# Two-layer transformer: stick-breaking attention, FFN, differential attention, routed experts

A Trainium2 kernel in raw Bass, and a series of changes to it. Each change is traced through the code, then its result is given.

The kernel runs two attention layers over 16 meta tokens and 256 sequence tokens, with a dense feed-forward after the first and eight routed experts after the second. Weights arrive by DMA in chunks into three `raw` slots; the scalar engine copies each into a high float32r part `wh`, the vector engine subtracts to form the low part `wl`, and the tensor engine sums the products in PSUM. Each engine has its own program in one block, and named semaphores such as `wh_ready`, `wl_ready` and `w_used` order the engines, while `step` on the vector engine waits for its own instruction to complete. The expert part loops over units of 128 tokens, eight experts plus up to three overflow units, whose number is worked out on the vector engine. The buffers of `layer0`, `feed_forward`, `layer1` and `experts` are allocated in turn by `phase` over the same SBUF bytes.

## The inputs

The reference program's inputs, by name, type and shape:

~~~text
x: float32 [1, 256, 1024]
meta_tokens: float32 [16, 1024]
norm_gains: float32 [2, 2, 1024]
sb_w_qkv: float32 [1, 1024, 3072]
sb_w_o: float32 [1, 1024, 1024]
diff_w_qkv: float32 [1, 1024, 3072]
diff_w_o: float32 [1, 1024, 1024]
diff_subln: float32 [1, 128]
diff_lambda_q1: float32 [1, 64]
diff_lambda_k1: float32 [1, 64]
diff_lambda_q2: float32 [1, 64]
diff_lambda_k2: float32 [1, 64]
ffn_w_gate: float32 [1, 1024, 2816]
ffn_w_up: float32 [1, 1024, 2816]
ffn_w_down: float32 [1, 2816, 1024]
moe_router: float32 [1, 1024, 8]
moe_w_gate: float32 [1, 8, 1024, 3584]
moe_w_up: float32 [1, 8, 1024, 3584]
moe_w_down: float32 [1, 8, 3584, 1024]
final_norm: float32 [1024]
~~~

## The kernel

This version passes the check below. Parts that the changes do not touch are left out, as marked.

~~~python
import math
from contextlib import ExitStack
import numpy as np
import concourse.bass as bass
from concourse import mybir
F32 = mybir.dt.float32
F32R = mybir.dt.float32r
I32 = mybir.dt.int32
ALU = mybir.AluOpType
ACT = mybir.ActivationFunctionType
AX_X = mybir.AxisListType.X
P = 128
D = 1024
KD = D // P
META = 16
SEQ = 256
L = META + SEQ
HD = 64
SB_HEADS = D // HD
DIFF_HEADS = D // (2 * HD)
FF = 2816
NF = FF // P
E = 8
FE = 3584
EPS = 1e-6
LAMBDA_INIT = 0.8 - 0.6 * math.exp(-0.3)
SCALE = HD ** -0.5
MASKED = -1e30
CHUNK = 4096
WIDE = CHUNK // KD
HALF = WIDE // P * P
QT = SEQ // P
BANK = 512
KT0 = (0, 0, L)
KT1 = (P, L, L - P)
KT2 = (2 * P, 2 * L - P, L - 2 * P)
KEY_TILES = (KT0, KT1, KT2)
SCW = KT2[1] + KT2[2]
C_SB_QKV = 0
C_SB_O = 6
C_UP = 8
N_UP = -(-FF // WIDE)
C_DOWN = C_UP + 2 * N_UP
N_DOWN = -(-NF // 4)
C_D_QKV = C_DOWN + N_DOWN
C_D_O = C_D_QKV + 6
C_MOE = C_D_O + 2
FC = FE // WIDE
CPU = 3 * FC
MAX_UNITS = E + 3
LOG_EXP = "natural_log_exp_and_others"
SILU = "silu_and_others"
def up_tiles(i):
    return min(4, NF - 4 * i)
def constants():
    r = np.arange(P)
    ident = np.eye(P, dtype=np.float32)
    from_here = (r[:, None] >= r[None, :]).astype(np.float32)
    ones = np.ones((P, P), np.float32)
    before = (r[:, None] < r[None, :]).astype(np.float32)
    keep = np.zeros((P, SCW), np.float32)
    for first, col, width in KEY_TILES:
        key = first + r[:, None]
        query = first + np.arange(width)[None, :]
        keep[:, col:col + width] = key < query
    neg_keep = -keep
    strict_bias = np.where(keep > 0, np.float32(0), np.float32(MASKED)).astype(np.float32)
    causal_bias = np.zeros((P, L), np.float32)
# ... lines 69 to 83 left out
    }
def build(nc, x, meta, gains, sb_qkv, sb_o, d_qkv, d_o, subln, lq1, lk1, lq2, lk2,
          ffn_gate, ffn_up, ffn_down, router, moe_gate, moe_up, moe_down, final_norm,
          c_base, c_neg_keep, c_bias, c_diff, c_route, out):
    ctx = ExitStack()
    with ctx:
        def sb(name, shape, dt=F32, where=ctx):
            return where.enter_context(nc.sbuf_tensor(name, shape, dt))
        def sem(name):
            return ctx.enter_context(nc.semaphore(name))
        ps = ctx.enter_context(nc.psum_tensor("ps", [P, 8, BANK], F32))
        raw = sb("raw", [P, 3, CHUNK])
        wh = sb("wh", [P, 2, CHUNK], F32R)
        wl = sb("wl", [P, 2, CHUNK], F32R)
        hT = sb("hT", [P, KD, L])
        xn = sb("xn", [P, KD * L])
        base = sb("base", [P, 3 * P])
        ident, from_here, ones = (base[:, i * P:(i + 1) * P] for i in range(3))
        rs = sb("rs", [P, L])
        var = sb("var", [P, L])
        rsT = sb("rsT", [P, 3])
        vecs = sb("vecs", [P, 48])
        eps = sb("eps", [P, 1])
        small = sb("small", [P, 16])
        neg_lam = sb("neg_lam", [P, 1])
        gsub = sb("gsub", [P, 1])
        xn3 = xn[:].rearrange("p (k t) -> p k t", t=L)
        nd = DIFF_HEADS * SEQ
        def phase(make):
            with ExitStack() as own:
                return make(own)
        def parts(own):
            return (sb("xh", [P, KD * L + P - META], F32R, where=own),
                    sb("xl", [P, KD * L + P - META], F32R, where=own))
        def heads0(own):
            return {"soft": sb("soft", [P, 2, SCW], where=own), "keepers": sb("keepers", [P, 3, SCW], where=own),
                    "att": sb("att", [P, 2, SCW], where=own), "bias": sb("bias", [P, SCW], where=own)}
        def heads1(own):
            return {"probs": sb("probs", [P, 2, 4, L], where=own), "wT": sb("wT", [P, 2, 3 * P + SEQ], where=own),
                    "sq": sb("head_sq", [P, 2, SEQ], where=own), "o": sb("head_o", [P, 2, SEQ], where=own)}
        def layer0(own):
            return {"q": sb("q0", [P, KD, L], where=own), "k": sb("k0", [P, KD * L + P - META], where=own),
                    "v": sb("v0", [P, 3, D], where=own),
                    "oh": sb("oh0", [P, KD * L], F32R, where=own), "ol": sb("ol0", [P, KD * L], F32R, where=own),
                    "neg_keep": sb("neg_keep", [P, SCW], where=own), "vec_rows": sb("vec_rows", [48, P], where=own)}
        def feed_forward(own):
            return {"ah": sb("ah", [P, NF, L], F32R, where=own), "al": sb("al", [P, NF, L], F32R, where=own)}
        def layer1(own):
            return {"q": sb("q1", [P, nd], where=own), "k": sb("k1", [P, KD * L], where=own),
                    "v": sb("v1", [P, 3, D], where=own),
                    "oh": sb("oh1", [P, nd], F32R, where=own), "ol": sb("ol1", [P, nd], F32R, where=own),
                    "con": sb("con", [P, L + P + 2 * L], where=own), "stat": sb("stat", [P, 2, 16], where=own)}
        def experts(own):
            b = {}
            for name, shape in (("tok", [P, QT, D]), ("acc", [P, QT, D]), ("pick", [P, QT, P]), ("pay", [P, QT, P]),
                                ("payT", [P, SEQ]), ("sil", [P, BANK]), ("act", [P, BANK]), ("y", [P, D]),
                                ("rcon", [P, 2 * P + 2 * E]), ("wr", [P, KD, E]), ("r", [P, 10, QT, E]),
                                ("one", [P, 8, QT]), ("pos", [P, QT, 12]), ("gate", [P, QT, 12]),
                                ("over", [P, 20, E]), ("unit_f", [P, 16])):
                b[name] = sb(name, shape, where=own)
            for name, width in (("gh", KD * P), ("gl", KD * P), ("eah", BANK), ("eal", BANK)):
                b[name] = sb(name, [P, width], F32R, where=own)
            b["unit_i"] = sb("unit_i", [1, 16], I32, where=own)
            return b
        xh, xl = phase(parts)
        h0, h1 = phase(heads0), phase(heads1)
        sq3 = phase(lambda own: sb("sq3", [P, KD, L], where=own))
        sb("overlay", [P, 2 * (KD * L + P - META)])
        b0, bf, b1, bm = phase(layer0), phase(feed_forward), phase(layer1), phase(experts)
        tokens_in, vec_rows = b0["v"], b0["vec_rows"]
        raw_landed = [sem(f"raw_landed{i}") for i in range(3)]
        wh_ready, wl_ready = sem("wh_ready"), sem("wl_ready")
        wh_used, w_used = sem("wh_used"), sem("w_used")
        base_in, keep_in, bias_in = sem("base_in"), sem("keep_in"), sem("bias_in")
        diff_in, route_in = sem("diff_in"), sem("route_in")
        x_in, vec_in, gain_in, rows_zero, stores = sem("x_in"), sem("vec_in"), sem("gain_in"), sem("rows_zero"), sem("stores")
        pads, turned, turned_act, turned_dve = sem("pads"), sem("turned"), sem("turned_act"), sem("turned_dve")
        vec_turned, vec_ev, lam_sum, lam_exp = sem("vec_turned"), sem("vec_ev"), sem("lam_sum"), sem("lam_exp")
        dve_step, act_step = sem("dve_step"), sem("act_step")
# ... lines 163 to 183 left out
        pay_ready, payT_done, payT_ev = sem("pay_ready"), sem("payT_done"), sem("payT_ev")
        y0_ev, y1_ev, sc_done, acc_done = sem("y0_ev"), sem("y1_ev"), sem("sc_done"), sem("acc_done")
        fin_sq, fin_root, fin_ready = sem("fin_sq"), sem("fin_root"), sem("fin_ready")
        def cols(w, i):
            return w[:, WIDE * i:min(WIDE * (i + 1), w.shape[1])].rearrange("(k p) n -> p k n", p=P)
        def rows(w, i):
            return w[WIDE * i:min(WIDE * (i + 1), w.shape[0]), :].rearrange("(k p) n -> p k n", p=P)
# ... lines 191 to 204 left out
        def raw_f(w):
            return w.bitcast(F32)
        def await_tile(eng, done, before, c, m, tiles):
            if m == tiles - 1:
                eng.wait_ge(w_used, c + 1)
            else:
                eng.wait_ge(done, before + m + 1)
        def tile_signal(ins, done, m, tiles):
            ins.then_inc(w_used if m == tiles - 1 else done, 1)
        block = ctx.enter_context(nc.Block())
        @block.sync
        def _(sp):
# ... lines 217 to 225 left out
            def load_unit(u, e):
                for j, (kind, i) in enumerate(unit_chunks):
                    slot = (C_MOE + j) % 3
                    sp.wait_ge(wl_ready, u * CPU + C_MOE + j - 2)
                    w = weights_of[kind]
                    if kind == "d":
                        src = w[bass.ds(e * FE + WIDE * i, WIDE), :]
                    else:
                        src = w[bass.ds(e * D, D), WIDE * i:WIDE * (i + 1)]
                    src = src.rearrange("(k p) n -> p k n", p=P)
                    dst = raw[:, slot, :].rearrange("p (k n) -> p k n", n=src.shape[2])
                    sp.dma_start(dst, src).then_inc(raw_landed[slot], 16)
# ... lines 238 to 269 left out
        def _(act):
            def split_high(c):
                act.wait_ge(raw_landed[c % 3], 16 * (c // 3 + 1))
                if c >= 2:
                    act.wait_ge(wh_used, c - 1)
                    act.wait_ge(wl_ready, c - 1)
                n = size[c]
                act.copy(wh[:, c % 2, 0:n], raw[:, c % 3, 0:n]).then_inc(wh_ready, 1)
            def a_step(ins):
                act_steps[0] += 1
                ins.then_inc(act_step, 1)
                act.wait_ge(act_step, act_steps[0])
            act_steps = [0]
            def gained_high(n, k):
                act.activation(xh[:, k * L:(k + 1) * L], hT[:, k, :], ACT.Identity,
                               scale=vecs[:, n * KD + k:n * KD + k + 1]).then_inc(xh_ready, 1)
            def square(n, k):
                act.activation(sq3[:, k, :] if n == 3 else xn3[:, k, :], hT[:, k, :], ACT.Square).then_inc(squared, 1)
            def root(n):
                act.wait_ge(summed, n + 1)
                a_step(act.activation(var[:], ps[:, 7, 0:L], ACT.Identity, bias=eps[:, 0:1], scale=1.0 / D))
                a_step(act.activation(rs[:], var[:], ACT.Ln))
                act.activation(rs[:], rs[:], ACT.Exp, scale=-0.5).then_inc(rooted, 1)
            def turn_root(n):
                act.wait_ge(rs_turned, n)
                for t in range(3 if n < 3 else 2):
                    w = META if (n, t) == (1, 2) else P
                    ins = act.copy(rsT[0:w, t:t + 1], ps[0:w, 6, 32 * t:32 * t + 1])
                ins.then_inc(rsT_ready, 1)
                act.wait_ge(rsT_ready, n)
# ... lines 300 to 325 left out
            for c in range(4, 6):
                for t in range(3):
                    vi = 3 * (c - 4) + t
                    await_tile(act, v_done, 2 * (c - 4), c, t, 3)
                    act.mul(b0["v"][:, t, (c - 4) * BANK:(c - 3) * BANK], ps[:, 4 + vi % 4, :],
                            rsT[:, t:t + 1]).then_inc(v_ev, 1)
                split_high(c + 2)
            for n in range(SB_HEADS + 4):
                if n < SB_HEADS:
                    a = h0["soft"][:, n % 2, :]
                    act.wait_ge(score_done, n + 1)
                    if n >= 2:
                        act.wait_ge(keep_ready, n - 1)
                    act.activation(a, ps[:, n % 4, 0:SCW], ACT.Abs).then_inc(abs_done, 1)
                    act.wait_ge(abs_done, 2 * n + 1)
                    act.activation(a, a, ACT.Exp, scale=-1.0).then_inc(abs_done, 1)
# ... lines 342 to 353 left out
            def residual_tile(n, k):
                act.wait_ge(residual, KD * (n - 1) + k + 1)
                gained_high(n, k)
                square(n, k)
# ... lines 358 to 382 left out
            for c in range(4, 6):
                for t in range(3):
                    vi = 3 * (c - 4) + t
                    await_tile(act, v_done, 4 + 2 * (c - 4), C_D_QKV + c, t, 3)
                    act.mul(b1["v"][:, t, (c - 4) * BANK:(c - 3) * BANK], ps[:, vi % 4, :],
                            rsT[:, t:t + 1]).then_inc(v_ev, 1)
                split_high(C_D_QKV + c + 2)
            for n in range(DIFF_HEADS + 4):
# ... lines 391 to 428 left out
            def unit_split(u, j):
                slot = (C_MOE + j) % 3
                act.wait_ge(raw_landed[slot], u * (16 * FC) + 16 * ((C_MOE + j) // 3 + 1))
                free = C_MOE + j - (1 if j else 0)
                act.wait_ge(wh_used, u * CPU + free)
                act.wait_ge(wl_ready, u * CPU + free)
                act.copy(wh[:, j % 2, :], raw[:, slot, :]).then_inc(wh_ready, 1)
            unit_split(0, 0)
            turn_root(3)
            for n in range(4):
                act.wait_ge(back_done, n + 1)
                act.mul(bm["tok"][:, n // 2, n % 2 * BANK:(n % 2 + 1) * BANK], ps[:, 1 + n, :],
                        rsT[:, n // 2:n // 2 + 1]).then_inc(back_ev, 1)
            act.wait_ge(gap_ready, 1)
            act.activation(bm["one"][:, 5, :], bm["one"][:, 4, :], ACT.Exp).then_inc(gap_exp, 1)
            for n in range(4, 8):
                act.wait_ge(back_done, n + 1)
                act.copy(bm["acc"][:, n % 4 // 2, n % 2 * BANK:(n % 2 + 1) * BANK], ps[:, 1 + n % 4, :]).then_inc(back_ev, 1)
            act.preload_act_table_set(SILU)
            unit_split(0, 1)
            def gathered_high():
                for h in range(2):
                    s = slice(h * BANK, (h + 1) * BANK)
                    act.copy(bm["gh"][:, s], ps[:, 5 + h, :]).then_inc(gh_ready, 1)
            act.wait_ge(gathered, 1)
# ... lines 454 to 456 left out
            with act.Fori(0, units) as u:
                def turned_high(i):
                    act.wait_ge(eT_done, u * FC + i + 1)
                    act.copy(bm["eah"][:], ps[:, 4, :]).then_inc(eah_ready, 1)
# ... lines 461 to 463 left out
                for j, (kind, i) in enumerate(unit_chunks):
                    if j + 2 < CPU:
                        unit_split(u, j + 2)
                    if kind == "g":
                        act.wait_ge(w_used, u * CPU + C_MOE + j + 1)
                        if i:
                            act.wait_ge(eprod_ready, u * FC + i)
# ... lines 471 to 473 left out
                    if kind == "d" and i + 1 < FC:
# ... lines 475 to 478 left out
                        if i + 1 == FC - 1:
                            act.wait_ge(gathered, u + 2)
                            gathered_high()
                act.wait_ge(w_used, u * CPU + C_MOE + CPU)
                act.copy(bm["y"][:, 0:BANK], ps[:, 2, :]).then_inc(y0_ev, 1)
            for t in range(QT):
                act.wait_ge(acc_done, units * 4 + 1)
                act.activation(bm["tok"][:, t, :], bm["acc"][:, t, :], ACT.Square,
                               accum_out=small[:, 4 + t:5 + t]).then_inc(fin_sq, 1)
            act.wait_ge(fin_sq, QT)
            act.activation(small[:, 6:8], small[:, 4:6], ACT.Sqrt, bias=eps[:, 0:1], scale=1.0 / D).then_inc(fin_root, 1)
        @block.vector
        def _(dve):
            steps = [0]
            def step(ins):
                steps[0] += 1
                ins.then_inc(dve_step, 1)
                dve.wait_ge(dve_step, steps[0])
            def split_low(c):
                dve.wait_ge(wh_ready, c + 1)
                if c >= 2:
                    dve.wait_ge(w_used, c - 1)
                n = size[c]
                dve.tensor_tensor(wl[:, c % 2, 0:n], raw[:, c % 3, 0:n], raw_f(wh[:, c % 2, 0:n]),
                                  ALU.subtract).then_inc(wl_ready, 1)
            def gained_low(n, k):
                dve.wait_ge(xh_ready, KD * n + k + 1)
                s = slice(k * L, (k + 1) * L)
                dve.scalar_tensor_tensor(out=xl[:, s], in0=hT[:, k, :], scalar=vecs[:, n * KD + k:n * KD + k + 1],
                                         in1=raw_f(xh[:, s]), op0=ALU.mult, op1=ALU.subtract).then_inc(xl_ready, 1)
            def polish(n):
                dve.wait_ge(rooted, n + 1)
                step(dve.scalar_tensor_tensor(out=var[:], in0=var[:], scalar=-0.5, in1=rs[:], op0=ALU.mult, op1=ALU.mult))
                step(dve.tensor_tensor(var[:], var[:], rs[:], ALU.mult))
                dve.scalar_tensor_tensor(out=rs[:], in0=var[:], scalar=1.5, in1=rs[:], op0=ALU.add,
                                         op1=ALU.mult).then_inc(rs_ready, 1)
                dve.wait_ge(rs_ready, n + 1)
            def feed_low(f):
                dve.wait_ge(ah_ready, f + 1)
                dve.tensor_tensor(bf["al"][:, f, :], xn3[:, f % 8, :], raw_f(bf["ah"][:, f, :]),
                                  ALU.subtract).then_inc(al_ready, 1)
            def add_tile(n, bank, first):
                dve.tensor_tensor(hT[:, n, first:L], hT[:, n, first:L], ps[:, bank, 0:L - first], ALU.add).then_inc(residual, 1)
            step(dve.memset(vec_rows[:], 0.0))
            dve.nop().then_inc(rows_zero, 1)
            dve.memset(eps[:], EPS).then_inc(pads, 1)
            dve.memset(rsT[:], 1.0).then_inc(pads, 1)
            dve.memset(raw_f(xh[:, KD * L:]), 0.0).then_inc(pads, 1)
            dve.memset(raw_f(xl[:, KD * L:]), 0.0).then_inc(pads, 1)
            dve.memset(b0["k"][:, KD * L:], 0.0).then_inc(pads, 1)
            for n in (1, 4):
                dve.wait_ge(turned, n + 1)
                src = ps[:, n, :].rearrange("p (k t) -> p k t", t=P)
                dve.tensor_copy(hT[:, 4 * (n // 3):4 * (n // 3) + 4, P:2 * P], src).then_inc(turned_dve, 1)
            dve.wait_ge(turned_dve, 2)
            dve.wait_ge(vec_ev, 1)
            for k in range(KD):
                gained_low(0, k)
            split_low(0)
            dve.tensor_tensor(small[:, 0:1], vecs[:, 33:34], vecs[:, 34:35], ALU.mult)
            step(dve.tensor_tensor(small[:, 1:2], vecs[:, 35:36], vecs[:, 36:37], ALU.mult))
            dve.tensor_scalar(gsub[:], vecs[:, 32:33], 1.0 - LAMBDA_INIT, None, ALU.mult).then_inc(lam_sum_in, 1)
            split_low(1)
            polish(0)
            dve.wait_ge(lam_exp, 1)
# ... lines 544 to 559 left out
            for n in range(SB_HEADS + 4):
                m = n - 2
                if 0 <= m < SB_HEADS:
                    dve.wait_ge(soft_done, m + 1)
                    if m >= 2:
                        dve.wait_ge(pv_done, m - 1)
                    dve.tensor_tensor(h0["att"][:, m % 2, :], ps[:, m % 4, 0:SCW], strict_bias,
                                      ALU.add).then_inc(expo_ready, 1)
                if n < SB_HEADS:
                    a = h0["soft"][:, n % 2, :]
                    dve.wait_ge(log_done, n + 1)
                    step(dve.scalar_tensor_tensor(out=a, in0=ps[:, n % 4, 0:SCW], scalar=0.0, in1=a,
                                                  op0=ALU.max, op1=ALU.add))
                    if n >= 3:
                        dve.wait_ge(soft_done, n - 2)
# ... lines 575 to 623 left out
            def rotate(tt):
                q = tt < KD
                w, first = (SEQ, META) if q else (L, 0)
                dst = b1["q"][:, tt * SEQ:(tt + 1) * SEQ] if q else b1["k"][:, (tt - KD) * L:(tt - KD + 1) * L]
                src = xn3[:, tt % 8, 0:w]
                dve.wait_ge(swap_done, tt + 1)
                dve.tensor_tensor(dst, ps[:, 4 + tt % 2, 0:w], sin[:, first:L], ALU.mult)
                step(dve.tensor_tensor(src, src, cos[:, first:L], ALU.mult))
                dve.tensor_tensor(dst, dst, src, ALU.add).then_inc(rope_done, 1)
            for c in range(6):
                for m in range(4 if c < 4 else 0):
# ... lines 635 to 648 left out
            for n in range(DIFF_HEADS + 5):
                if n < DIFF_HEADS:
# ... lines 651 to 653 left out
                    for comp in range(2):
                        dve.wait_ge(ds_done, 2 * n + comp + 1)
                        for t in range(2):
                            j, c0, w = 2 * t + comp, t * (P + META), P + META if t == 0 else L
                            ins = dve.tensor_tensor_reduce(
                                h1["probs"][:, n % 2, j, 0:w], ps[:, (2 * n + comp) % 4, c0:c0 + w],
                                causal[:, L - w:L], 1.0, -3e38, ALU.add, ALU.max, st[:, j:j + 1])
                        ins.then_inc(ds_free, 1)
                    dve.wait_ge(ds_free, 2 * n + 2)
                    dve.tensor_scalar(st[:, 4:8], st[:, 0:4], -1.0, None, ALU.mult).then_inc(max_ready, 1)
                m = n - 1
                if 0 <= m < DIFF_HEADS:
# ... lines 666 to 669 left out
                    for t in range(2):
# ... lines 671 to 673 left out
                        dve.scalar_tensor_tensor(out=p1, in0=p2, scalar=st[:, 12 + t:13 + t], in1=p1,
                                                 op0=ALU.mult, op1=ALU.add).then_inc(mix_ready, 1)
                m = n - 2
                if 0 <= m < DIFF_HEADS:
# ... lines 678 to 695 left out
            def unit_split(u, j):
                slot = (C_MOE + j) % 3
                dve.wait_ge(wh_ready, u * CPU + C_MOE + j + 1)
                dve.wait_ge(w_used, u * CPU + C_MOE + j - (1 if j else 0))
                dve.tensor_tensor(wl[:, j % 2, :], raw[:, slot, :], raw_f(wh[:, j % 2, :]), ALU.subtract).then_inc(wl_ready, 1)
            r, one, over, unit_f = bm["r"], bm["one"], bm["over"], bm["unit_f"]
            lg, key, top1, lg2, key2, top2, sel, gat, posp, posm = (r[:, i] for i in range(10))
            m1, m2, gap, eg, g1, g2 = one[:, 0], one[:, 1], one[:, 4], one[:, 5], one[:, 6], one[:, 7]
            dve.wait_ge(route_in, 32)
            before, slots, desc = bm["rcon"][:, 0:P], bm["rcon"][:, P:2 * P], bm["rcon"][:, 2 * P:2 * P + E]
            dve.memset(bm["pos"][:], 0.0)
            dve.memset(bm["gate"][:], 0.0)
            dve.wait_ge(logit_done, 1)
            step(dve.tensor_copy(lg, ps[:, 0, 0:QT * E].rearrange("p (t e) -> p t e", e=E)))
            def best(src, key, top, m, km):
                step(dve.tensor_reduce(m, src, AX_X, ALU.max))
                for t in range(QT):
                    ins = dve.scalar_tensor_tensor(out=key[:, t], in0=src[:, t], scalar=m[:, t:t + 1], in1=desc,
                                                   op0=ALU.is_equal, op1=ALU.mult)
                step(ins)
                step(dve.tensor_reduce(km, key, AX_X, ALU.max))
                for t in range(QT):
                    ins = dve.tensor_scalar(top[:, t], key[:, t], km[:, t:t + 1], None, ALU.is_equal)
                step(ins)
            best(lg, key, top1, m1, one[:, 2])
            step(dve.scalar_tensor_tensor(out=lg2, in0=top1, scalar=-3e38, in1=lg, op0=ALU.mult, op1=ALU.add))
            best(lg2, key2, top2, m2, one[:, 3])
            dve.tensor_tensor(sel, top1, top2, ALU.add).then_inc(sel_ready, 1)
            step(dve.tensor_tensor(gap, m2, m1, ALU.subtract))
            dve.wait_ge(rsT_ready, 3)
            dve.tensor_tensor(gap, gap, rsT[:, 0:QT], ALU.mult).then_inc(gap_ready, 1)
            unit_split(0, 0)
            dve.wait_ge(gap_exp, 1)
            step(dve.tensor_scalar(g1, eg, 1.0, None, ALU.add))
            step(dve.reciprocal(g1, g1))
            step(dve.tensor_tensor(g2, eg, g1, ALU.mult))
# ... lines 732 to 734 left out
            for t in range(QT):
                ins = dve.scalar_tensor_tensor(out=bm["gate"][:, t, 0:E], in0=top2[:, t], scalar=g2[:, t:t + 1],
                                               in1=gat[:, t], op0=ALU.mult, op1=ALU.add)
            step(ins)
            dve.wait_ge(pos_done, 1)
            step(dve.scalar_tensor_tensor(out=bm["pos"][:, :, 0:E],
                                          in0=ps[:, 7, 0:QT * E].rearrange("p (t e) -> p t e", e=E), scalar=1.0,
                                          in1=sel, op0=ALU.add, op1=ALU.mult))
            posp = bm["pos"][:, :, 0:E]
            def pick(u):
                for t in range(QT):
                    ins = dve.tensor_scalar(bm["pick"][:, t, :], slots, bm["pos"][:, t, bass.ds(u, 1)], None, ALU.is_equal)
                ins.then_inc(pick_ready, 1)
            pick(0)
            numbers = bm["rcon"][:, 2 * P + E:2 * P + 2 * E]
            more = over[:, 0]
            dve.tensor_scalar(posm, posp, float(P), None, ALU.subtract)
            dve.memset(unit_f[:], 0.0)
            step(dve.tensor_scalar(more, ps[:, 7, QT * E:(QT + 1) * E], P + 0.5, None, ALU.is_gt))
            step(dve.tensor_tensor_scan(over[:, 1], more, more, 0.0, ALU.bypass, ALU.add))
            step(dve.tensor_tensor(over[:, 1], over[:, 1], more, ALU.mult))
            for j in range(MAX_UNITS - E):
                ins = dve.tensor_scalar(over[:, 2 + j], over[:, 1], float(j + 1), None, ALU.is_equal)
            step(ins)
            for j in range(MAX_UNITS - E):
                dve.tensor_tensor_reduce(over[:, 5 + 5 * j], over[:, 2 + j], numbers, 1.0, 0.0, ALU.mult, ALU.add,
                                         unit_f[:, E + j:E + j + 1])
                for t in range(QT):
                    dve.tensor_tensor_reduce(over[:, 6 + 5 * j + 2 * t], over[:, 2 + j], posm[:, t], 1.0, 0.0, ALU.mult, ALU.add,
                                             bm["pos"][:, t, E + j:E + j + 1])
                    dve.tensor_tensor_reduce(over[:, 7 + 5 * j + 2 * t], over[:, 2 + j], bm["gate"][:, t, 0:E], 1.0, 0.0, ALU.mult,
                                             ALU.add, bm["gate"][:, t, E + j:E + j + 1])
            step(dve.tensor_reduce(unit_f[:, 15:16], more, AX_X, ALU.add))
            step(dve.tensor_scalar(unit_f[:, 15:16], unit_f[:, 15:16], float(E), None, ALU.add))
            dve.tensor_copy(bm["unit_i"][:], unit_f[0:1, :]).then_inc(routed, 1)
            def gathered_low(k):
                for h in range(2):
                    s = slice(h * BANK, (h + 1) * BANK)
                    dve.wait_ge(gh_ready, k * 2 + h - 1)
                    dve.tensor_tensor(bm["gl"][:, s], ps[:, 5 + h, :], raw_f(bm["gh"][:, s]), ALU.subtract).then_inc(gl_ready, 1)
            gathered_low(1)
            unit_split(0, 1)
            dve.wait_ge(routed, 1)
            units = dve.value_load(bm["unit_i"][0:1, 15:16], min_val=E, max_val=MAX_UNITS)
            dve.wait_ge(back_ev, 8)
            dve.nop().then_inc(acc_done, 1)
            with dve.Fori(0, units) as u:
                def turned_low(i):
                    dve.wait_ge(eah_ready, u * FC + i + 1)
                    dve.tensor_tensor(bm["eal"][:], ps[:, 4, :], raw_f(bm["eah"][:]), ALU.subtract).then_inc(eal_ready, 1)
                with dve.If(u > 0):
                    unit_split(u, 0)
                    unit_split(u, 1)
                for j, (kind, i) in enumerate(unit_chunks):
                    if kind == "u":
                        dve.wait_ge(esil_ready, u * FC + i + 1)
                        dve.wait_ge(w_used, u * CPU + C_MOE + j + 1)
                        if i:
                            dve.wait_ge(eT_done, u * FC + i)
                        dve.tensor_tensor(bm["act"][:], bm["sil"][:], ps[:, 1, :], ALU.mult).then_inc(eprod_ready, 1)
                    if j + 2 < CPU:
                        unit_split(u, j + 2)
                    if (kind, i) == ("u", 0):
                        turned_low(0)
                    if kind == "d" and i + 1 < FC:
                        turned_low(i + 1)
                        if i == 1:
                            for t in range(QT):
                                ins = dve.tensor_scalar(bm["pay"][:, t, :], slots, bm["pos"][:, t, bass.ds(u, 1)],
                                                        bm["gate"][:, t, bass.ds(u, 1)], ALU.is_equal, ALU.mult)
                            ins.then_inc(pay_ready, 1)
                        if i == 4:
                            dve.wait_ge(gathered, u + 1)
                            pick(u + 1)
                        if i + 1 == FC - 1:
                            gathered_low(u + 2)
                dve.wait_ge(w_used, u * CPU + C_MOE + CPU)
                dve.tensor_copy(bm["y"][:, BANK:D], ps[:, 3, :]).then_inc(y1_ev, 1)
                for n in range(4):
                    dve.wait_ge(sc_done, u * 4 + n + 1)
                    a = bm["acc"][:, n // 2, n % 2 * BANK:(n % 2 + 1) * BANK]
                    dve.tensor_tensor(a, a, ps[:, (7, 4, 5, 6)[n], :], ALU.add).then_inc(acc_done, 1)
            dve.wait_ge(gain_in, 16)
            dve.wait_ge(fin_root, 1)
            dve.reciprocal(small[:, 8:10], small[:, 6:8]).then_inc(fin_rec, 1)
            dve.wait_ge(fin_rec, 1)
            for t in range(QT):
                dve.scalar_tensor_tensor(out=bm["tok"][:, t, :], in0=bm["acc"][:, t, :], scalar=small[:, 8 + t:9 + t],
                                         in1=xn[:, 0:D], op0=ALU.mult, op1=ALU.mult).then_inc(fin_ready, 1)
        @block.tensor
        def _(pe):
# ... lines 826 to 854 left out
            def norm_sum(n):
                src = sq3 if n == 3 else xn3
                for k in range(KD):
                    pe.wait_ge(squared, KD * n + k + 1)
                    ins = pe.matmul(ps[:, 7, 0:L], ones, src[:, k, :], start=(k == 0), stop=(k == KD - 1))
                ins.then_inc(summed, 1)
            def turn_rs(n, firsts):
                pe.wait_ge(rs_ready, n)
                for t, first in enumerate(firsts):
                    w = min(P, L - first)
                    ins = pe.transpose(ps[0:w, 6, 32 * t:32 * t + 32], rs[0:32, first:first + w], ident[0:32, 0:32])
                ins.then_inc(rs_turned, 1)
            def gained_parts(n):
                return lambda k: pe.wait_ge(xl_ready, KD * n + k + 1)
            pe.wait_ge(base_in, 16)
            pe.wait_ge(x_in, 64)
            for n in range(6):
                g, t = n // 3, n % 3
                w = P if t < 2 else META
                for k in range(4):
                    ins = pe.transpose(ps[:, n, k * w:(k + 1) * w],
                                       tokens_in[0:w, t, (4 * g + k) * P:(4 * g + k + 1) * P], ident[0:w, 0:w])
                ins.then_inc(turned, 1)
            pe.wait_ge(vec_in, 96)
            pe.transpose(ps[:, 6, 0:48], vec_rows[:, :], ident[0:48, 0:48]).then_inc(vec_turned, 1)
            def part(x_, s, stride):
                return lambda k: x_[:, k * stride + s.start:k * stride + s.stop]
            pe.wait_ge(pads, 5)
            for c in range(4):
                for m in range(4):
                    tt = 4 * c + m
                    if tt >= 4:
                        pe.wait_ge(tile_ev, tt - 3)
                    lh, ins = feature_product(ps[:, tt % 4, 0:L], c, KD, m * P, WIDE,
                                              part(xh, slice(0, L), L), part(xl, slice(0, L), L),
                                              await_k=gained_parts(0) if tt == 0 else None)
                    tile_signal(ins, tile_done, m, 4)
                    if tt == 0:
                        norm_sum(0)
                    if tt == 1:
                        pe.wait_ge(lam_sum_in, 1)
                        pe.matmul(ps[:, 5, 0:2], ones, small[:, 0:2], start=True, stop=True).then_inc(lam_sum, 1)
                    if tt == 4:
                        turn_rs(1, (0, P, 2 * P))
                lh.then_inc(wh_used, 1)
            for c in range(4, 6):
# ... lines 901 to 939 left out
            def out_projection(c0, width, ready, oh, ol, freed):
                pe.wait_ge(ol_ready, ready)
                for c in range(c0, c0 + 2):
                    for m in range(4):
                        n = 4 * (c - c0) + m
                        if n >= 4:
                            pe.wait_ge(residual, freed + n - 3)
                        lh, ins = feature_product(ps[:, n % 4, 0:width], c, KD, m * P, WIDE,
                                                  part(oh, slice(0, width), width), part(ol, slice(0, width), width))
                        tile_signal(ins, add_done, m, 4)
                    lh.then_inc(wh_used, 1)
# ... lines 951 to 980 left out
            def swapped(tt):
                w = SEQ if tt < KD else L
                pe.wait_ge(tile_ev, 16 + tt + 1)
                if tt == 0:
                    pe.wait_ge(diff_in, 16)
                if tt >= 2:
                    pe.wait_ge(rope_done, tt - 1)
                pe.matmul(ps[:, 4 + tt % 2, 0:w], swap, xn3[:, tt % 8, 0:w], start=True, stop=True).then_inc(swap_done, 1)
# ... lines 989 to 1092 left out
            def gather(k):
                pe.wait_ge(pick_ready, k + 1)
                for f in range(KD):
                    for t in range(QT):
                        ins = pe.matmul(ps[:, 5 + f // 4, f % 4 * P:(f % 4 + 1) * P], bm["tok"][:, t, f * P:(f + 1) * P],
                                        bm["pick"][:, t, :], start=(t == 0), stop=(t == QT - 1))
                ins.then_inc(gathered, 1)
# ... lines 1100 to 1103 left out
            with pe.Fori(0, units) as u:
                gh, gl = bm["gh"], bm["gl"]
                def up(i, kind):
                    j, bank = at[kind, i], 0 if kind == "g" else 1
                    high, low = wh[:, j % 2, :], wl[:, j % 2, :]
                    if i:
                        pe.wait_ge(esil_ready if kind == "g" else eprod_ready, u * FC + i)
                    pe.wait_ge(wh_ready, u * CPU + C_MOE + j + 1)
                    for k in range(KD):
                        w, s = high[:, k * WIDE:(k + 1) * WIDE], slice(k * P, (k + 1) * P)
                        pe.matmul(ps[:, bank, :], gh[:, s], w, start=(k == 0), stop=False)
                        ins = pe.matmul(ps[:, bank, :], gl[:, s], w, start=False, stop=False)
                    ins.then_inc(wh_used, 1)
                    pe.wait_ge(wl_ready, u * CPU + C_MOE + j + 1)
                    for k in range(KD):
                        s = slice(k * P, (k + 1) * P)
                        ins = pe.matmul(ps[:, bank, :], gh[:, s], low[:, k * WIDE:(k + 1) * WIDE], start=False, stop=(k == KD - 1))
                    ins.then_inc(w_used, 1)
                def down(i):
# ... lines 1123 to 1125 left out
                    pe.wait_ge(eal_ready, u * FC + i + 1)
                    pe.wait_ge(wh_ready, u * CPU + C_MOE + j + 1)
                    for k in range(4):
                        s = slice(k * P, (k + 1) * P)
                        for h in range(2):
                            w = high[:, k * D + h * BANK:k * D + (h + 1) * BANK]
                            pe.matmul(ps[:, 2 + h, :], ah[:, s], w, start=(i == 0 and k == 0), stop=False)
                            ins = pe.matmul(ps[:, 2 + h, :], al[:, s], w, start=False, stop=False)
                    ins.then_inc(wh_used, 1)
                    pe.wait_ge(wl_ready, u * CPU + C_MOE + j + 1)
                    for k in range(4):
                        s = slice(k * P, (k + 1) * P)
                        for h in range(2):
                            w = low[:, k * D + h * BANK:k * D + (h + 1) * BANK]
                            ins = pe.matmul(ps[:, 2 + h, :], ah[:, s], w, start=False, stop=(i == FC - 1 and k == 3))
                    ins.then_inc(w_used, 1)
                pe.wait_ge(gl_ready, u * 2 + 2)
                for i in range(FC):
# ... lines 1144 to 1150 left out
                    else:
                        pe.wait_ge(acc_done, u * 4 + 1)
                    for k in range(4):
                        s = slice(k * P, (k + 1) * P)
# ... lines 1155 to 1167 left out
                for n in range(4):
                    t, half = n // 2, n % 2
                    pe.matmul(ps[:, (7, 4, 5, 6)[n], :], bm["payT"][:, t * P:(t + 1) * P],
                              bm["y"][:, half * BANK:(half + 1) * BANK], start=True, stop=True).then_inc(sc_done, 1)
_INS = ["x", "meta_tokens", "norm_gains", "sb_w_qkv", "sb_w_o", "diff_w_qkv", "diff_w_o", "diff_subln",
        "diff_lambda_q1", "diff_lambda_k1", "diff_lambda_q2", "diff_lambda_k2", "ffn_w_gate", "ffn_w_up",
        "ffn_w_down", "moe_router", "moe_w_gate", "moe_w_up", "moe_w_down", "final_norm"]
def kernel(**inputs):
# ... lines 1176 to 1179 left out
    for name, a in [(n, inputs[n]) for n in _INS] + list(constants().items()):
        a = np.ascontiguousarray(a)
        arrays[f"in_{name}"] = a
        args.append(nc.dram_tensor(f"in_{name}", a.shape, mybir.dt.from_np(a.dtype), kind="ExternalInput").ap())
    args.append(nc.dram_tensor("out", (1, SEQ, D), F32, kind="ExternalOutput").ap())
# ... lines 1185 to 1188 left out
~~~

## The check

Each version is built for the chip and then run in the instruction-level simulator with its race detector on. The run must end, and the outputs must be finite and agree with the reference within bounds. A version can fail by a data race (a PSUM bank conflict among them), a semaphore race, a deadlock, NaN or inf, wrong values, a read of memory that it has not written, or a refusal by the build. The simulator fills memory that was never written with NaN and refuses most reads of bytes that still belong to an earlier tile.

## Change 1, to the kernel above

~~~diff
--- before.py
+++ after.py
@@ -751,7 +751,7 @@
             dve.tensor_scalar(posm, posp, float(P), None, ALU.subtract)
             dve.memset(unit_f[:], 0.0)
             step(dve.tensor_scalar(more, ps[:, 7, QT * E:(QT + 1) * E], P + 0.5, None, ALU.is_gt))
-            step(dve.tensor_tensor_scan(over[:, 1], more, more, 0.0, ALU.bypass, ALU.add))
+            step(dve.tensor_tensor_scan(over[:, 1], more, more, 0.0, ALU.add, ALU.max))
             step(dve.tensor_tensor(over[:, 1], over[:, 1], more, ALU.mult))
             for j in range(MAX_UNITS - E):
                 ins = dve.tensor_scalar(over[:, 2 + j], over[:, 1], float(j + 1), None, ALU.is_equal)
@@ -778,6 +778,11 @@
             units = dve.value_load(bm["unit_i"][0:1, 15:16], min_val=E, max_val=MAX_UNITS)
             dve.wait_ge(back_ev, 8)
             dve.nop().then_inc(acc_done, 1)
+            def add_unit(u):
+                for n in range(4):
+                    dve.wait_ge(sc_done, u * 4 + n + 1)
+                    a = bm["acc"][:, n % 2, n // 2 * BANK:(n // 2 + 1) * BANK]
+                    dve.tensor_tensor(a, a, ps[:, (7, 4, 5, 6)[n], :], ALU.add).then_inc(acc_done, 1)
             with dve.Fori(0, units) as u:
                 def turned_low(i):
                     dve.wait_ge(eah_ready, u * FC + i + 1)
~~~

The change gives the `tensor_tensor_scan` that fills `over[:, 1]` the operators `ALU.add` and `ALU.max` in place of `ALU.bypass` and `ALU.add`, and defines a function `add_unit` ahead of the unit loop. Two things are to be checked: whether the new operator pair still yields the running count of `more`, and whether defining `add_unit` leaves the instructions that update `bm["acc"]` and `acc_done` as they were.

`more` holds 1.0 where an expert's count in `ps[:, 7, QT * E:(QT + 1) * E]` exceeds `P + 0.5`, and 0.0 elsewhere, over 8 columns. The scan carries a state s that starts at 0.0: the first operator joins s with the first operand, and the second joins that result with the second operand. `ALU.bypass, ALU.add` therefore passes s through and adds `more`. `ALU.add, ALU.max` gives max(s + more, more). Since s is a sum of zeros and ones and never negative, the maximum is s + more; flags 1, 0, 1, 1 give 1, 1, 2, 3 under either pair. The write of `more` and the scan both stay inside `step`, so each reader follows a completed write.

`add_unit` is local to the vector block, and the rest of that block is printed without a call to it. Its `n % 2` row index disagrees with the tensor engine's `t, half = n // 2, n % 2`, yet it emits no instruction. `acc_done` still receives 1 from the `nop` and 4 per unit, which meets `units * 4 + 1` on the scalar engine.

Verdict: it passes the check.

Result: the version passed the check.

## Change 2, to the kernel above

~~~diff
--- before.py
+++ after.py
@@ -757,12 +757,12 @@
                 ins = dve.tensor_scalar(over[:, 2 + j], over[:, 1], float(j + 1), None, ALU.is_equal)
             step(ins)
             for j in range(MAX_UNITS - E):
-                dve.tensor_tensor_reduce(over[:, 5 + 5 * j], over[:, 2 + j], numbers, 1.0, 0.0, ALU.mult, ALU.add,
+                dve.tensor_tensor_reduce(over[:, 5], over[:, 2 + j], numbers, 1.0, 0.0, ALU.mult, ALU.add,
                                          unit_f[:, E + j:E + j + 1])
                 for t in range(QT):
-                    dve.tensor_tensor_reduce(over[:, 6 + 5 * j + 2 * t], over[:, 2 + j], posm[:, t], 1.0, 0.0, ALU.mult, ALU.add,
+                    dve.tensor_tensor_reduce(over[:, 5], over[:, 2 + j], posm[:, t], 1.0, 0.0, ALU.mult, ALU.add,
                                              bm["pos"][:, t, E + j:E + j + 1])
-                    dve.tensor_tensor_reduce(over[:, 7 + 5 * j + 2 * t], over[:, 2 + j], bm["gate"][:, t, 0:E], 1.0, 0.0, ALU.mult,
+                    dve.tensor_tensor_reduce(over[:, 5], over[:, 2 + j], bm["gate"][:, t, 0:E], 1.0, 0.0, ALU.mult,
                                              ALU.add, bm["gate"][:, t, E + j:E + j + 1])
             step(dve.tensor_reduce(unit_f[:, 15:16], more, AX_X, ALU.add))
             step(dve.tensor_scalar(unit_f[:, 15:16], unit_f[:, 15:16], float(E), None, ALU.add))
~~~

The change sends the elementwise output of every `tensor_tensor_reduce` in the overflow loop to the one row `over[:, 5]`, where each had a row of its own. Two things are to be checked: whether successive writes of `over[:, 5]` with no wait between them are ordered on the one engine, and whether every later reader takes only the accumulated columns of `unit_f`, `bm["pos"]` and `bm["gate"]`.

`MAX_UNITS - E` is 3 and `QT` is 2, so the loop issues 3 × (1 + 2 × 2) = 15 reduces. In the kernel their elementwise outputs take rows 5 to 19, one each. Here all 15 write `over[:, 5]`. The `step(ins)` ahead of the loop waits on `dve_step`, which covers the first reduce, with `numbers`. That reduce carries no increment, and the second, with `posm[:, t]` at j = 0 and t = 0, is issued with no wait behind it. The Trainium skill's page "VectorE: DVE Perf Modes" calls the gap between two vector instructions a start-to-start gap and not a data-visibility fence. The second write of row 5 is therefore unordered against the first, a write-after-write race.

The printed readers of `over` take rows 0 to 4; of what the reduces write, `pick`, the `bm["pay"]` writes and `unit_i` use only the accumulated columns, each with an address of its own. No printed instruction reads row 5, so a chip would lose no value; the race detector's rule is what breaks, at the second reduce.

Verdict: it fails with a data race.

Result: the version failed with a data race.

~~~text
RaceCondition: Single-core race (core 0)
WRITE(over) without proper synchronization with prior op WRITE(over) which is DVE instruction #514, but this WRITE is only synchronized with DVE instructions through #513.
Prior Instruction I-2498 : DVE TENSOR_TENSOR_REDUCE wait:S[dve_step]>=97 out=[dt.float32@over_set+40:[[160, 128], [1, 8]], dt.float32@unit_f_set+8:[[16, 128], [1, 1]]] in=[dt.float32@over_set+16:[[160, 128], [1, 8]], dt.float32@rcon_set+264:[[272, 128], [1, 8]], 0, 1] isa_opcode=174 verify=True op_name=TENSOR_TENSOR_REDUCE rd1_en=True subdim=0 shape=CustomDveShape.TTSS imm2=0.0 row=2 perf_max=0 stateful=False 
[cut]
~~~

## Change 3, to the kernel above

~~~diff
--- before.py
+++ after.py
@@ -139,7 +139,7 @@
                                 ("payT", [P, SEQ]), ("sil", [P, BANK]), ("act", [P, BANK]), ("y", [P, D]),
                                 ("rcon", [P, 2 * P + 2 * E]), ("wr", [P, KD, E]), ("r", [P, 10, QT, E]),
                                 ("one", [P, 8, QT]), ("pos", [P, QT, 12]), ("gate", [P, QT, 12]),
-                                ("over", [P, 20, E]), ("unit_f", [P, 16])):
+                                ("over", [P, 8, E]), ("unit_f", [P, 16])):
                 b[name] = sb(name, shape, where=own)
             for name, width in (("gh", KD * P), ("gl", KD * P), ("eah", BANK), ("eal", BANK)):
                 b[name] = sb(name, [P, width], F32R, where=own)
@@ -757,12 +757,12 @@
                 ins = dve.tensor_scalar(over[:, 2 + j], over[:, 1], float(j + 1), None, ALU.is_equal)
             step(ins)
             for j in range(MAX_UNITS - E):
-                dve.tensor_tensor_reduce(over[:, 5 + 5 * j], over[:, 2 + j], numbers, 1.0, 0.0, ALU.mult, ALU.add,
+                dve.tensor_tensor_reduce(over[:, 5], over[:, 2 + j], numbers, 1.0, 0.0, ALU.mult, ALU.add,
                                          unit_f[:, E + j:E + j + 1])
                 for t in range(QT):
-                    dve.tensor_tensor_reduce(over[:, 6 + 5 * j + 2 * t], over[:, 2 + j], posm[:, t], 1.0, 0.0, ALU.mult, ALU.add,
+                    dve.tensor_tensor_reduce(over[:, 5], over[:, 2 + j], posm[:, t], 1.0, 0.0, ALU.mult, ALU.add,
                                              bm["pos"][:, t, E + j:E + j + 1])
-                    dve.tensor_tensor_reduce(over[:, 7 + 5 * j + 2 * t], over[:, 2 + j], bm["gate"][:, t, 0:E], 1.0, 0.0, ALU.mult,
+                    dve.tensor_tensor_reduce(over[:, 5], over[:, 2 + j], bm["gate"][:, t, 0:E], 1.0, 0.0, ALU.mult,
                                              ALU.add, bm["gate"][:, t, E + j:E + j + 1])
             step(dve.tensor_reduce(unit_f[:, 15:16], more, AX_X, ALU.add))
             step(dve.tensor_scalar(unit_f[:, 15:16], unit_f[:, 15:16], float(E), None, ALU.add))
~~~

The change sends the elementwise output of every overflow `tensor_tensor_reduce` to `over[:, 5]` and shortens `over` from 20 rows to 8. Two things are to be checked: whether the back-to-back writes of `over[:, 5]` are ordered and never read, and whether the buffers allocated after `over`, from `unit_f` to `unit_i`, overlay at their new addresses only bytes whose earlier users have finished.

The first reduce of the loop, with `numbers`, starts behind `step(ins)` and writes `over[:, 5]`. It increments nothing. The next one, with `posm[:, t]` at j = 0 and t = 0, writes the same 8 columns of row 5 with no wait between them, and 13 more follow. Issue order on the vector queue gives no completion of the earlier write, and the kernel's own `step` exists to supply that wait. The two writes of row 5 are unordered: a data race at the second reduce. Printed readers use rows 0 to 4 only, so a chip would not lose a value here.

Eight rows still contain every index in use, 0 to 5. Dropping 12 rows of 8 floats moves `unit_f` and all behind it down 384 bytes: `unit_f` from float 7632 to 7536 of the region, the end of `eal` from 10720 to 10624. In `layer1`, `oh` and `ol` span floats 7296 to 11392, so the moved buffers overlay the same two buffers as at 20 rows, and the same waits cover them. The shift is harmless; the writes of `over` break the version.

Verdict: it fails with a data race.

Result: the version failed with a data race.

~~~text
RaceCondition: Single-core race (core 0)
WRITE(over) without proper synchronization with prior op WRITE(over) which is DVE instruction #514, but this WRITE is only synchronized with DVE instructions through #513.
Prior Instruction I-2498 : DVE TENSOR_TENSOR_REDUCE wait:S[dve_step]>=97 out=[dt.float32@over_set+40:[[64, 128], [1, 8]], dt.float32@unit_f_set+8:[[16, 128], [1, 1]]] in=[dt.float32@over_set+16:[[64, 128], [1, 8]], dt.float32@rcon_set+264:[[272, 128], [1, 8]], 0, 1] isa_opcode=174 verify=True op_name=TENSOR_TENSOR_REDUCE rd1_en=True subdim=0 shape=CustomDveShape.TTSS imm2=0.0 row=2 perf_max=0 stateful=False 
[cut]
~~~
